# A change to a kernel

A Trainium2 kernel in raw Bass. Each change is traced through the code before it is run; then its result is given, and at the end why.

## The inputs

From the reference program:

~~~python
D_MODEL = 1024
BATCH = 1
SEQ = 256
DEPTH = 2
N_MIXERS = 2
N_A_LAYERS = (DEPTH + 1) // 2
N_B_LAYERS = DEPTH // 2
GLA_HEADS = 4
GLA_DK = (D_MODEL // 2) // GLA_HEADS
GLA_DV = D_MODEL // GLA_HEADS
GLA_GATE_RANK = 16
GLA_GATE_NORM = 16.0
GLA_CHUNK = 64
GLA_QK = GLA_HEADS * GLA_DK
GLA_V = GLA_HEADS * GLA_DV
GLA_IN = 2 * GLA_QK + 2 * GLA_V + 2 * GLA_GATE_RANK
DIFF_HEADS = 8
DIFF_DH = D_MODEL // DIFF_HEADS // 2
DIFF_QK = DIFF_HEADS * 2 * DIFF_DH
DIFF_V = DIFF_HEADS * 2 * DIFF_DH
DIFF_IN = 2 * DIFF_QK + DIFF_V
Q_BLOCK = 128
REL_BUCKETS = 32
REL_MAX_DIST = 128
D_FF = 2816
EPS = 1e-6
DEPTH_2 = 1
CTX_LEN = 256
GRID_W = 64
ATT_HEADS = 8
ATT_KV_HEADS = 2
ATT_GROUP = ATT_HEADS // ATT_KV_HEADS
ATT_HEAD_DIM = 64
WINDOW = 128
ATT_BLOCK = 128
ROPE_BASE = 10000.0
ROPE_AXIS_DIM = ATT_HEAD_DIM // 2
ML_HEADS = 4
ML_V_DIM = 128
ML_QK_DIM = 64
ML_CHUNK = 64
ML_CONV = 3
ATT_WIDTH = ATT_HEADS * ATT_HEAD_DIM
ATT_KV_WIDTH = ATT_KV_HEADS * ATT_HEAD_DIM
def setup_inputs(seed=0):
    out = dict(first_inputs(seed))
    for name, value in second_inputs(seed + 1).items():
        if name != "x":
            out[name + "_2"] = value
    return out
def setup_inputs(seed=0):
    import zlib
    import numpy as np
    out = dict(_drawn_inputs(seed))
    spreads = {}
    factors = {'gla_o_norm_g': 4.17,
     'diff_qk_norm_g': 4.176,
     'diff_subln_g': 6.499,
     'g_pre_mix_2': 5.955,
     'attn_sink_2': 8.0,
     'g_mlstm_out_2': 36.857,
     'g_post_mix_2': 18.347,
     'g_pre_ffn_2': 10.892,
     'g_post_ffn_2': 19.326}
    for name, (base, spread) in spreads.items():
        noise = np.random.default_rng([zlib.crc32(name.encode()), seed]).standard_normal(out[name].shape)
        drawn = base * np.exp(spread * noise) if base else spread * noise
        out[name] = __import__('jax').numpy.asarray(drawn.astype(out[name].dtype))
    for name, factor in factors.items():
        out[name] = (out[name] * factor).astype(out[name].dtype)
    return out
~~~

## The kernel

This version passes the check below. Parts that the changes do not touch are left out, as marked.

~~~python
from contextlib import ExitStack
import numpy as np
import concourse.bass as bass
from concourse import mybir
F32 = mybir.dt.float32
F32R = mybir.dt.float32r
U8 = mybir.dt.uint8
ALU = mybir.AluOpType
ACT = mybir.ActivationFunctionType
AX = mybir.AxisListType
P = 128
S = 256
D = 1024
KT = D // P
TT = S // P
FF = 2816
EPS = 1e-6
UC = 256
# ... lines 19 to 21 left out
GH, GDK, GDV, GRANK = 4, 128, 256, 16
# ... lines 23 to 25 left out
AH, AKV, AHD, ATG = 8, 2, 64, 4
# ... lines 27 to 42 left out
def build_blocks(nc, A, C, out, stages=ALL_STAGES, scratch=None):
# ... lines 44 to 53 left out
    with ctx:
# ... lines 55 to 57 left out
        def sem(name):
            if name not in sems:
                sems[name] = ctx.enter_context(nc.semaphore(name))
            return sems[name]
# ... lines 62 to 65 left out
        h_hi, h_lo = h_both[:, :, 0, :], h_both[:, :, 1, :]
# ... lines 67 to 71 left out
        ident = sb("ident", [P, P])
# ... lines 73 to 100 left out
        acc = ctx.enter_context(nc.psum_tensor("acc", [P, TT, D], F32))
        banks = ctx.enter_context(nc.psum_tensor("banks", [P, 4, 512], F32))
        bank = [banks[:, n, :] for n in range(4)]
# ... lines 104 to 111 left out
        def load_rows_of_pairs(sp, u, rows):
            slot = u % RING
            sp.wait_ge(sem("unit_split"), u - RING + 1)
# ... lines 115 to 117 left out
        def load_unit(sp, u, source):
            slot = u % RING
            if u >= RING:
                sp.wait_ge(sem("unit_split"), u - RING + 1)
# ... lines 122 to 124 left out
        def split_hi(eng, u):
            slot = u % RING
            eng.wait_ge(sem(f"unit_landed{slot}"), landed(u))
            if u >= RING:
                eng.wait_ge(sem("unit_used"), u - RING + 1)
            eng.activation(w_hi[:, slot, :], w_raw[:, slot, :], ACT.Copy).then_inc(sem("unit_hi"), 1)
        def split_lo(eng, u):
            slot = u % RING
            eng.wait_ge(sem("unit_hi"), u + 1)
            eng.tensor_tensor(w_lo[:, slot, :], w_raw[:, slot, :], w_hi[:, slot, :].bitcast(F32),
                              ALU.subtract).then_inc(sem("unit_split"), 1)
# ... lines 136 to 142 left out
        def transposed_columns(pe, u, outs, tok, n_tok, h_wait=None, col0=0):
            pe.wait_ge(sem("unit_split"), u + 1)
            hi, lo = as_columns(w_hi, u), as_columns(w_lo, u)
            for ct, o in enumerate(outs):
                c = slice(col0 + ct * P, col0 + (ct + 1) * P)
                for k in range(KT):
                    if h_wait is not None and ct == 0:
                        pe.wait_ge(sem("h_ready"), h_wait + k + 1)
# ... lines 151 to 154 left out
        def natural_columns(pe, u, outs, tok, h_wait=None, n_cols=UC):
            pe.wait_ge(sem("unit_split"), u + 1)
            hi, lo = as_columns(w_hi, u), as_columns(w_lo, u)
            for t, o in enumerate(outs):
                r = slice(tok + t * P, tok + (t + 1) * P)
                for k in range(KT):
                    if h_wait is not None and k % 2 == 0:
                        pe.wait_ge(sem("h_ready"), h_wait + t * KT + k + 2)
# ... lines 163 to 165 left out
        def row_quarter(pe, u, left, t, half, first, last):
            hi, lo = as_rows(w_hi, u), as_rows(w_lo, u)
            c, r = slice(half * 512, half * 512 + 512), slice(t * P, (t + 1) * P)
            for k in range(2):
                a = left(k)
                for n, (x, w) in enumerate(((a[0], hi), (a[0], lo), (a[1], hi))):
                    mm = pe.matmul(acc[:, t, c], x[:, r], w[:, k, c], start=first and k + n == 0,
                                   stop=last and k + n == 3)
            return mm
        def add_rows(pe, u, left, first):
            pe.wait_ge(sem("unit_split"), u + 1)
            for t in range(TT):
                for half in range(2):
                    mm = row_quarter(pe, u, left, t, half, first, False)
            mm.then_inc(sem("unit_used"), 1)
        def last_rows(pe, name, left, ready):
            u = base[name] + n_stage_units(name) - 2
            following = next_stage(name)
            ready(0)
            pe.wait_ge(sem("unit_split"), u + 1)
            for half in range(2):
                row_quarter(pe, u, left(0), 0, half, False, False)
            ready(1)
            pe.wait_ge(sem("unit_split"), u + 2)
            for half in range(2):
                row_quarter(pe, u + 1, left(1), 0, half, False, True).then_inc(sem("quarter_summed"), 1)
            row_quarter(pe, u, left(0), 1, 0, False, False)
            row_quarter(pe, u, left(0), 1, 1, False, False).then_inc(sem("unit_used"), 1)
            row_quarter(pe, u + 1, left(1), 1, 0, False, True).then_inc(sem("quarter_summed"), 1)
            if following and name not in POST_STAGES:
                norm_turn(pe, following, 0)
            row_quarter(pe, u + 1, left(1), 1, 1, False, True).then_inc(sem("unit_used"), 1)
            if following and name in POST_STAGES:
                norm_turn(pe, following, 0)
                keep_warm(pe, 20)
# ... lines 201 to 207 left out
        def h_ready_before(name):
            return sum({"gla": 3 * KT, "diff": 3 * KT, "mix": 4 * KT}.get(n, 2 * KT) for n in stages[:index[name]])
# ... lines 210 to 231 left out
        def norm_low(dve, name, t, pairs):
            _, n, h0, tok, g, mod = stage_norm(name)
            c = slice(tok + t * P, tok + (t + 1) * P)
            for pair in pairs:
                dve.wait_ge(sem("h_hi_ready"), h0 + t * KT + 2 * pair + 2)
                for k in (2 * pair, 2 * pair + 1):
                    if mod is None:
                        dve.scalar_tensor_tensor(h_lo[:, k, c], norm_place(t, k), g(k), h_hi[:, k, c].bitcast(F32),
                                                 ALU.mult, ALU.subtract).then_inc(sem("h_ready"), 1)
# ... lines 241 to 243 left out
                if mod is not None:
                    ks = slice(2 * pair, 2 * pair + 2)
                    dve.wait_ge(sem("h_full_ready"), KT + 2 * KT * (mods_before(n) - 1) + t * KT + 2 * pair + 2)
                    dve.tensor_tensor(h_lo[:, ks, c], h_full[:, ks, t * P:(t + 1) * P], h_hi[:, ks, c].bitcast(F32),
                                      ALU.subtract).then_inc(sem("h_ready"), 2)
# ... lines 249 to 263 left out
        def norm_high(eng, name, t, pairs):
            _, _, _, tok, g, mod = stage_norm(name)
            for pair in pairs:
                eng.wait_ge(sem("norm_turned"), norm_turned(name, t, pair))
                for k in (2 * pair, 2 * pair + 1):
                    out_ = h_hi[:, k, tok + t * P:tok + (t + 1) * P]
                    if mod is None:
                        eng.activation(out_, norm_place(t, k), ACT.Copy, scale=g(k)).then_inc(sem("h_hi_ready"), 1)
                    else:
                        eng.activation(out_, norm_place(t, k), ACT.Identity, bias=mod[:, 1, k:k + 1],
                                       scale=mod[:, 0, k:k + 1]).then_inc(sem("h_hi_ready"), 1)
# ... lines 275 to 290 left out
        def norm_turn(pe, name, t):
            h0 = stage_norm(name)[2]
            for k in range(KT):
                if k % 4 == 0:
                    pe.wait_ge(sem("norm_scaled"), 4 * stage_norm(name)[1] + 2 * t + k // 4 + 1)
                if t and k in (4, 6):
                    pe.wait_ge(sem("h_ready"), h0 + k + 2)
                pe.transpose(norm_place(t, k), xn[:, t, k * P:(k + 1) * P], ident[:, :]).then_inc(sem("norm_turned"), 1)
# ... lines 299 to 349 left out
        def ffn_scalar(eng, name):
# ... lines 351 to 353 left out
            for i in range(NI):
                if i == 0:
                    split_hi(eng, ffn_unit(name, 1, "gate"))
                eng.wait_ge(sem("unit_used"), ffn_unit(name, i, "gate") + 1)
                if i + steps > 0:
                    eng.wait_ge(sem("act_ready"), i + steps)
                eng.activation(silu_tiles, summands(GATE)[1], ACT.Copy).then_inc(sem("gate_low"), 1)
# ... lines 361 to 364 left out
                if i < NI - 1:
                    eng.wait_ge(sem("unit_used"), ffn_unit(name, i, "up") + 1)
                    if i + steps > 0:
                        eng.wait_ge(sem("act_lo_ready"), i + steps)
                    eng.activation(act_tiles, summands(UP)[1], ACT.Copy).then_inc(sem("up_low"), 1)
                    split_hi(eng, ffn_unit(name, i + 1, "up"))
                eng.wait_ge(sem("act_ready"), i + steps + 1)
                if i >= 1 and not act_apart(name, i):
                    eng.wait_ge(sem("unit_used"), ffn_unit(name, i - 1, "down") + 1)
                eng.activation(act_pair(name, i)[0], act_tiles, ACT.Copy).then_inc(sem("act_hi_ready"), 1)
# ... lines 375 to 385 left out
        def ffn_vector(eng, name):
# ... lines 387 to 389 left out
            for i in range(NI):
# ... lines 391 to 405 left out
                else:
                    eng.wait_ge(sem("unit_used"), ffn_unit(name, i, "up") + 1)
# ... lines 408 to 413 left out
                hi, lo = act_pair(name, i)
                eng.tensor_tensor(lo, act_tiles, hi.bitcast(F32), ALU.subtract).then_inc(sem("act_lo_ready"), 1)
# ... lines 416 to 437 left out
        def residual(eng, name, t, half, scale):
            if (t, half) == (TT - 1, 1):
                eng.wait_ge(sem("unit_used"), base[name] + n_stage_units(name))
# ... lines 441 to 445 left out
        def ffn_tensor(pe, name):
            steps = index_ffn[name] * NI
            h0 = h_ready_before(name)
            def first_columns():
# ... lines 450 to 452 left out
                def high(side, t, k):
                    w, c = as_columns(w_hi, units[side]), slice(t * P, (t + 1) * P)
                    for ct, o in enumerate(outs(side)):
                        pe.matmul(o[:, :, c], w[:, k, ct * P:(ct + 1) * P], h_both[:, k, :, S + t * P:S + (t + 1) * P],
                                  start=t + k == 0, stop=False)
# ... lines 458 to 460 left out
                for k in range(ahead):
                    if k % 2 == 0:
                        pe.wait_ge(sem("h_ready"), h0 + k + 2)
# ... lines 464 to 474 left out
                for k in range(KT):
                    if k % 2 == 0:
                        pe.wait_ge(sem("h_ready"), h0 + KT + k + 2)
                    for side in range(2):
                        high(side, 1, k)
                for side, u in enumerate(units):
                    pe.wait_ge(sem("unit_split"), u + 1)
# ... lines 482 to 486 left out
                    last.then_inc(sem("unit_used"), 1)
            def hidden_columns(u, at):
                hi, lo = as_columns(w_hi, u), as_columns(w_lo, u)
                t = slice(S, 2 * S)
                outs = [banks[:, at + ct, :].rearrange("p (a b) -> p a b", a=2) for ct in range(2)]
                def high(ct, k):
                    return pe.matmul(outs[ct], hi[:, k, ct * P:(ct + 1) * P], h_both[:, k, :, t], start=k == 0,
                                     stop=k == KT - 1)
# ... lines 495 to 498 left out
                pe.wait_ge(sem("unit_split"), u + 1)
# ... lines 500 to 505 left out
            def hidden_tiles(i):
                hi, lo = act_pair(name, i)
# ... lines 508 to 513 left out
            for i in range(1, NI):
                pe.wait_ge(sem("gate_summed"), steps + i)
                hidden_columns(ffn_unit(name, i, "gate"), GATE).then_inc(sem("unit_used"), 1)
# ... lines 517 to 519 left out
                if i < NI - 1:
                    hidden_columns(ffn_unit(name, i, "up"), UP).then_inc(sem("unit_used"), 1)
# ... lines 522 to 525 left out
                else:
                    transposed_columns(pe, ffn_unit(name, i, "up"), [bank[UP][:, 0:S], bank[UP + 1][:, 0:S]], S, S)\
                        .then_inc(sem("unit_used"), 1)
# ... lines 529 to 531 left out
            def ready(n):
                pe.wait_ge(sem("act_lo_ready"), steps + NI - 1 + n)
                if n == 0 and with_ada and name in ADA_STAGES[1:]:
                    pe.wait_ge(sem("gate_summed"), steps + NI)
                    ada_fold_tensor(pe, ADA_STAGES.index(name))
# ... lines 537 to 543 left out
        N_GLA_IN = 13
        GLA_COPIES = ("gate0_0", "gate0_1", "lr", "q0", "q1", "k0", "k1", "value0_0", "value0_1", "value1_0", "value1_1",
                      "gate1_0", "gate1_1")
        def gla_has(what):
            return GLA_COPIES.index(what) + 1
# ... lines 549 to 552 left out
        gla_queries_back, gla_queries = (region(QUERIES_AT + n * GH * S, GH * S) for n in range(2))
        gla_keys, gla_keys_back = (region(KEYS_AT + n * GH * S, GH * S) for n in range(2))
        gla_keys_joined = region(9216, GH * S)
        gla_abs = region(6144, 2, GH * S)
        gla_q = region(8192, GH, S)
        gla_k = region(KEYS_AT, GH, S)
# ... lines 559 to 561 left out
        gla_s = region(14336, 2, 2, GH * P)
# ... lines 563 to 565 left out
        gla_o = region(2048, TT, D)
        gla_junk = region(6144, TT, D)
        def gla_totals(d, level):
            n = GH * S >> level
            return region(TOTALS_AT + 2 * GH * S * d + 2 * (GH * S - n), n)
        def gla_halves(at, m, h, t):
            start = arena[:, at + h * S + t * P:at + h * S + (t + 1) * P]
            return bass.AP(start.tensor, start.offset, [[arena_cols, P], [2 * m, P // (2 * m)], [m + GH * S, 2], [1, m]])
        def gla_sync(sp, name):
# ... lines 575 to 587 left out
            for n in range(4):
                load_unit(sp, u + N_GLA_IN + n, wo[:, n])
# ... lines 590 to 596 left out
        def gla_scalar(eng, name):
            u = base[name]
            def used(n):
                eng.wait_ge(sem("unit_used"), gla_unit_done(n))
# ... lines 601 to 605 left out
            def gate_tile(pair, t):
                pair_done(pair, t)
                dst = gla_g1[:, t, :] if pair else gla_gates[t][:, :]
                eng.activation(dst, pair_bank(pair)[t], ACT.Silu).then_inc(sem("gla_copied"), 1)
            def value_tile(pair, t):
                pair_done(pair, t)
                c = slice((pair - 1) * 2 * UC, pair * 2 * UC)
                eng.activation(gla_v[:, t, c], pair_bank(pair)[t], ACT.Copy).then_inc(sem("gla_copied"), 1)
            def copied(n):
                used(n)
                b = bank[3 - (n - GLA_LR) % 2]
                if n == GLA_LR:
                    eng.activation(gla_lr[0:32, :], b[96:128, 0:S], ACT.Copy).then_inc(sem("gla_copied"), 1)
# ... lines 619 to 623 left out
                if not queries:
                    eng.activation(gla_keys_back[:, c], b[:, :], ACT.Copy)
                eng.activation(dst[:, c], b[:, :], ACT.Copy, scale=(GDK ** -0.5 if queries else 1.0))\
                    .then_inc(sem("gla_copied"), 1)
            def joined(level):
                eng.wait_ge(sem("gla_keys_doubled"), level)
                m = 1 << level
                for b, weighted in ((0, gla_keys), (1, gla_keys_back)):
                    c = slice(b * m, (b + 1) * m)
                    last = eng.activation(gla_blocks(gla_keys_joined, m)[:, :, c], gla_blocks(weighted, m)[:, :, c], ACT.Copy)
                last.then_inc(sem("gla_joined"), 1)
            split_hi(eng, u + 2)
            gate_tile(0, 0)
            split_hi(eng, u + 3)
            gate_tile(0, 1)
            split_hi(eng, u + 4)
            copied(GLA_LR)
            split_hi(eng, u + 5)
# ... lines 642 to 648 left out
            split_hi(eng, u + 6)
            for d in range(2):
                eng.wait_ge(sem("gla_abs"), 4 * d + 4)
                eng.activation(gla_abs[:, d, :], gla_abs[:, d, :], ACT.Exp, scale=-1.0).then_inc(sem("gla_exp"), 1)
# ... lines 653 to 656 left out
            split_hi(eng, u + 7)
            for d in range(2):
                eng.wait_ge(sem("gla_log_decay"), d + 1)
                eng.activation(gla_totals(d, 0), gla_la[:, d, :], ACT.Exp, scale=1.0 / GNORM)\
                    .then_inc(sem("gla_decay"), 1)
            copied(GLA_K)
            split_hi(eng, u + 8)
            copied(GLA_K + 1)
            split_hi(eng, u + 9)
            joined(1)
            split_hi(eng, u + 10)
# ... lines 668 to 670 left out
            split_hi(eng, u + 11)
            value_tile(1, 1)
            joined(4)
            split_hi(eng, u + 12)
            joined(5)
            value_tile(2, 0)
            joined(6)
            split_hi(eng, u + 13)
            value_tile(2, 1)
            split_hi(eng, u + 14)
            gate_tile(3, 0)
            for t in range(TT):
                for h in range(GH):
                    if h % 2 == 0:
                        eng.wait_ge(sem("gla_out"), 2 * t + h // 2 + 1)
                    n = GH * t + h
# ... lines 687 to 704 stand in the diff
                m = 1 << level
                eng.wait_ge(sem("gla_scores"), level + 1)
                eng.wait_ge(sem("gla_totals"), 2 * level)
                def half(weighted, d, b):
                    totals = gla_totals(d, level).rearrange("p (n b) -> p n b", b=2)
                    part = gla_blocks(weighted, m)[:, :, b * m:(b + 1) * m]
                    other = totals[:, :, 1 - b:2 - b].broadcast_to([P, GH * S // (2 * m), m])
                    return eng.tensor_tensor(part, part, other, ALU.mult)
                half(gla_keys, 0, 0)
                half(gla_keys_back, 1, 1).then_inc(sem("gla_keys_doubled"), 1)
                half(gla_queries, 0, 1)
                half(gla_queries_back, 1, 0).then_inc(sem("gla_weighted"), 1)
            def kept(level):
                if level < GLEVELS - 1:
                    eng.wait_ge(sem("gla_scores"), level + 1)
                    for t in range(TT):
                        eng.wait_ge(sem("gla_kept"), 2 * level + t + 1)
                        eng.copy_predicated(gla_s[:, t, t, :].rearrange("p (h i) -> p h i", h=GH),
                                            level_mask[:, level:level + 1, :].broadcast_to([P, GH, P]),
                                            acc_bank[2 * (level % 2) + t].rearrange("p (h i) -> p h i", h=GH))\
# ... lines 725 to 740 left out
            for d in range(2):
                eng.wait_ge(sem("gla_softplus"), d + 1)
                eng.wait_ge(sem("gla_min"), 4 * d + 4)
                eng.tensor_tensor(gla_la[:, d, :], gla_la[:, d, :], gla_abs[:, d, :], ALU.subtract)\
                    .then_inc(sem("gla_log_decay"), 1)
            split_lo(eng, u + 7)
            eng.wait_ge(sem("gla_copied"), gla_has("q1"))
# ... lines 748 to 752 left out
            split_lo(eng, u + 8)
            split_lo(eng, u + 9)
            eng.wait_ge(sem("masks_ready"), 1)
            eng.wait_ge(sem("gla_own"), 1)
            for t in range(TT):
                eng.tensor_copy(gla_s[:, t, t, :], bank[t][:, :]).then_inc(sem("gla_kept"), 1)
            for level in range(GLEVELS):
                if level < GLEVELS - 1:
                    doubled(level)
                kept(level)
                if level in (1, 2):
                    split_lo(eng, u + 9 + level)
# ... lines 765 to 787 stand in the diff
        def gla_pool(pool, name):
            for level in range(GLEVELS - 2):
                for d in range(2):
                    if level == 0:
                        pool.wait_ge(sem("gla_decay"), d + 1)
                    else:
                        pool.wait_ge(sem("gla_totals"), 2 * (level - 1) + d + 1)
                    totals = gla_totals(d, level).rearrange("p (n b) -> p n b", b=2)
                    pool.tensor_tensor(gla_totals(d, level + 1).unsqueeze(2), totals[:, :, 0:1], totals[:, :, 1:2],
                                       ALU.mult).then_inc(sem("gla_totals"), 1)
            for t in range(TT):
                c = slice(GH * t, GH * (t + 1))
                pool.wait_ge(sem("gla_squares"), GH * (t + 1))
                pool.tensor_scalar(mean_sq[:, c], ssq[:, c], 1.0 / GDV, EPS, ALU.mult, ALU.add)\
                    .then_inc(sem("mean_ready"), 1)
                mean_wait(pool)
                pool.tensor_tensor(rstd[:, c], mean_sq[:, c], minus_half[:, c], ALU.pow).then_inc(sem("gla_rstd"), 1)
# ... lines 805 to 819 stand in the diff
                eng.wait_ge(sem("mixer_transposed"), 4 * mixers_before(name) + b + 1)
                scale = scale_of(b) if scale_of else 1.0
                eng.activation(h_hi[:, 2 * b:2 * b + 2, S:2 * S], bank[b][:, :].rearrange("p (k t) -> p k t", k=2),
                               ACT.Copy, scale=scale).then_inc(sem("h_hi_ready"), 2)
        def mixer_split_vector(eng, name, scale_of=None, pairs=range(4)):
            h0 = h_ready_before(name) + 2 * KT
            for b in pairs:
                eng.wait_ge(sem("h_hi_ready"), h0 + 2 * b + 2)
                scale = scale_of(b) if scale_of else 1.0
                eng.scalar_tensor_tensor(h_lo[:, 2 * b:2 * b + 2, S:2 * S],
# ... lines 830 to 843 stand in the diff
            def pair_product(n, k, t, h, low):
                w = (w_lo if low else w_hi)[:, (u + n) % RING, :].rearrange("p (k c) -> p k c", k=4)
                pair, deep = (0, n) if n < GLA_LR else (1 + (n - GLA_PAIRS) // 2, (n - GLA_PAIRS) % 2)
                kk = 4 * deep + k
                last = kk == KT - 1 and (low if pair == 0 and t == 0 else h is h_lo)
                return pe.matmul(pair_bank(pair)[t], h[:, kk, S + t * P:S + (t + 1) * P], w[:, k, :],
                                 start=kk == 0 and h is h_hi and not low, stop=last)
            def half_unit(n, t):
                pe.wait_ge(sem("unit_split"), u + n + 1)
                for k in range(4):
                    pair_product(n, k, t, h_hi, False)
                    pair_product(n, k, t, h_hi, True)
                    last = pair_product(n, k, t, h_lo, False)
                return last
            def first_pair():
                def arrived(t, pair):
                    pe.wait_ge(sem("h_ready"), h0 + t * KT + 2 * pair + 2)
                pe.wait_ge(sem("unit_split"), u + 1)
                for k in range(4):
                    if k % 2 == 0:
                        arrived(0, k // 2)
                    pair_product(0, k, 0, h_hi, False)
                    pair_product(0, k, 0, h_hi, True)
                    pair_product(0, k, 0, h_lo, False)
                pe.wait_ge(sem("unit_hi"), u + 2)
                for k in range(4):
# ... lines 870 to 873 left out
                    for h in (h_hi, h_lo):
                        pair_product(1, k, 0, h, False)
                pe.wait_ge(sem("unit_split"), u + 2)
                for k in range(4):
                    last = pair_product(1, k, 0, h_hi, True)
                last.then_inc(sem("gla_tile_done"), 1)
                for deep in range(2):
                    for k in range(4):
                        if k % 2 == 0:
                            arrived(1, 2 * deep + k // 2)
                        pair_product(deep, k, 1, h_hi, False)
                        pair_product(deep, k, 1, h_hi, True)
                        last = pair_product(deep, k, 1, h_lo, False)
                    last.then_inc(sem("unit_used"), 1)
            def unit(n):
                b = bank[3 - (n - GLA_LR) % 2]
                if n >= GLA_LR + 2:
                    pe.wait_ge(sem("gla_copied"), gla_has(("lr", "q0", "q1")[n - GLA_LR - 2]))
# ... lines 892 to 895 left out
                last.then_inc(sem("unit_used"), 1)
            def fill(n, t):
                pair, deep = 1 + (n - GLA_PAIRS) // 2, (n - GLA_PAIRS) % 2
                if not deep:
                    if pair == 2:
                        pe.wait_ge(sem("gla_kept"), t + 1)
                    else:
                        pe.wait_ge(sem("gla_copied"), gla_has(f"k{t}" if pair == 1 else f"value0_{t}"))
                last = half_unit(n, t)
                if deep and t == 0:
                    last.then_inc(sem("gla_tile_done"), 1)
                elif t:
                    last.then_inc(sem("unit_used"), 1)
            def scores(level):
# ... lines 910 to 915 left out
                for i in range(TT):
                    for h in range(GH):
# ... lines 918 to 934 left out
            pe.wait_ge(sem("gla_copied"), gla_has("lr"))
# ... lines 936 to 944 left out
            fill(7, 0)
            pe.wait_ge(sem("gla_copied"), gla_has("k1"))
            for t in range(TT):
                for h in range(GH):
# ... lines 949 to 953 left out
            behind = (((7, 1),), ((8, 0),), ((8, 1), (9, 0)), ((9, 1),), ((10, 0),), ((10, 1), (11, 0)), ((11, 1),),
                      ((12, 0),))
            for level in range(GLEVELS):
                scores(level)
                for n, t in behind[level]:
                    fill(n, t)
            for i in range(TT):
                pe.wait_ge(sem("gla_kept"), 2 * GLEVELS + 1 + i)
                for h in range(GH):
                    if i == 0:
                        pe.wait_ge(sem("gla_copied"), gla_has("value0_1" if h < GH // 2 else "value1_1"))
                    for j in range(TT):
                        last = pe.matmul(acc[:, i, h * GDV:(h + 1) * GDV], gla_s[:, j, i, h * P:(h + 1) * P],
# ... lines 967 to 983 stand in the diff
        diff_qkv = region(2048, N_DIFF_IN, TT, UC)
        diff_p = region(2048, 2, 2 * S)
        diff_pt = region(3072, 2, 2 * S)
        diff_o = region(4096, TT, D)
        diff_sq = region(16896, 2, TT * UC)
        diff_q = region(8192, DH, S)
        diff_k = region(10240, DH, S)
        diff_bias = region(12288, DH, TT, S)
        diff_lv = region(16384, 4, DDH)
        diff_dot = region(16640, 2)
        diff_neg_lam = region(16642, 1)
        diff_qg = region(16643, 1)
# ... lines 996 to 1011 left out
        def diff_scalar(eng, name):
            u = base[name]
            split_hi(eng, u + 2)
            def unit(j):
                eng.wait_ge(sem("unit_used"), u + j + 1)
                eng.activation(diff_qkv[:, j, :, :].rearrange("p t c -> p (t c)"), unit_bank(j), ACT.Copy)\
# ... lines 1018 to 1024 left out
                if j < 11:
                    split_hi(eng, u + j + 3)
                if 2 <= j < 6:
# ... lines 1028 to 1030 left out
                    eng.activation(diff_q[:, 2 * n:2 * n + 2, :].rearrange("p h t -> p (h t)"), acc_bank[n], ACT.Copy,
                                   scale=diff_qg[:, :]).then_inc(sem("diff_q_ready"), 1)
            def exps(h):
                for n in range(4):
# ... lines 1035 to 1037 left out
                    eng.activation(e, e, ACT.Exp, bias=diff_max[:, h, n:n + 1], scale=-1.0, accum_out=diff_sum[:, h, n:n + 1])\
# ... lines 1039 to 1050 left out
            for h in range(DH):
# ... lines 1052 to 1058 left out
                eng.activation(diff_pt[:, h % 2, :], bank[h % 2][:, :], ACT.Copy).then_inc(sem("diff_pt_ready"), 1)
# ... lines 1060 to 1064 left out
            high = lambda *pairs: mixer_split_scalar(eng, name, lambda b: diff_og[:, :], pairs)
            high(0, 1)
            squares(DH - 1)
            split_hi(eng, u + N_DIFF_IN + 2)
            split_hi(eng, u + N_DIFF_IN + 3)
            high(2, 3)
# ... lines 1071 to 1074 left out
        def diff_vector(eng, name):
# ... lines 1076 to 1108 left out
            def logits(h):
# ... lines 1110 to 1112 left out
                for n in range(4):
                    c, t = n // 2, n % 2
                    eng.tensor_tensor_reduce(out=diff_e[:, h % 2, c, t * S:(t + 1) * S],
                                             in0=acc_bank[2 * (h % 2) + c][:, t * S:(t + 1) * S],
                                             in1=diff_bias[:, h, t, :], scale=1.0, scalar=3.0e38, op0=ALU.add,
                                             op1=ALU.min, accum_out=diff_max[:, h, n:n + 1])\
                        .then_inc(sem("diff_maxed"), 1)
            def combine(h):
# ... lines 1121 to 1123 left out
                if h == 0:
                    eng.wait_ge(sem("diff_exp_dots"), 1)
                    eng.scalar_tensor_tensor(diff_neg_lam[:, :], diff_dot[:, 1:2], LAM_INIT, diff_dot[:, 0:1],
                                             ALU.subtract, ALU.subtract).then_inc(sem("diff_lam"), 1)
# ... lines 1128 to 1144 left out
            def normed(b):
                eng.wait_ge(sem("diff_o_rstd"), b + 1)
                for t in range(TT):
                    g = diff_o[:, t, 2 * b * P:(2 * b + 2) * P].rearrange("p (g d) -> p g d", d=P)
                    r = rstd[:, 4 * b + 2 * t:4 * b + 2 * t + 2]
                    ins = eng.tensor_tensor(g, g, r.unsqueeze(2).broadcast_to([P, 2, P]), ALU.mult)
                ins.then_inc(sem("diff_normed"), 1)
# ... lines 1152 to 1174 left out
        def diff_loads(pool, before):
            steps = index_ffn[before] * NI
            pool.wait_ge(sem("strips_stored"), 16)
            for t in range(TT):
                for p in range(0, P, STRIP_COPIES):
                    pool.wait_ge(sem("act_ready"), steps + 2 + t * 4 + p // (2 * STRIP_COPIES))
                    src = bass.AP(scratch.tensor, S - 1 - t * P - p,
                                  [[2 * S - 1, STRIP_COPIES], [P * 2 * S, DH], [1, S]])
                    pool.dma_start(diff_bias[p:p + STRIP_COPIES, :, t, :], src).then_inc(sem("bias_loaded"), 16)
# ... lines 1184 to 1202 left out
        def diff_tensor(pe, name):
            u = base[name]
            h0 = h_ready_before(name)
            def unit(j):
# ... lines 1207 to 1209 left out
                natural_columns(pe, u + j, [b[:, 0:UC], b[:, UC:2 * UC]], S).then_inc(sem("unit_used"), 1)
            def first_unit(t):
                pe.wait_ge(sem("unit_split"), u + 1)
                return natural_columns(pe, u, [unit_bank(0)[:, t * UC:(t + 1) * UC]], S + t * P, h0 + t * KT)
            def second_unit_high_first():
                hi, lo, o = as_columns(w_hi, u + 1), as_columns(w_lo, u + 1), unit_bank(1)[:, 0:UC]
# ... lines 1216 to 1219 left out
                pe.wait_ge(sem("unit_split"), u + 2)
                for k in range(KT):
                    pe.matmul(o, h_hi[:, k, S:S + P], lo[:, k, :], start=False, stop=k == KT - 1)
            def turned(n):
                pe.wait_ge(sem("diff_scaled"), n + 1)
                if n >= 4:
                    pe.wait_ge(sem("diff_q_ready"), n - 3)
                for hh in range(2):
                    for t in range(TT):
                        c = hh * S + t * P
                        last = pe.transpose(acc_bank[n % 4][:, c:c + P], diff_qkv[:, n, t, hh * P:(hh + 1) * P],
                                            ident[:, :])
                last.then_inc(sem("diff_transposed"), 1)
# ... lines 1233 to 1244 left out
            def last_unit_part(part):
                j = N_DIFF_IN - 1
                hi, lo, o = as_columns(w_hi, u + j), as_columns(w_lo, u + j), unit_bank(j)
                if part == 0:
                    pe.wait_ge(sem("unit_split"), u + j + 1)
# ... lines 1250 to 1256 left out
                if part == 5:
                    last.then_inc(sem("unit_used"), 1)
# ... lines 1259 to 1289 left out
            first_unit(1).then_inc(sem("unit_used"), 1)
            natural_columns(pe, u + 1, [unit_bank(1)[:, UC:2 * UC]], S + P).then_inc(sem("unit_used"), 1)
# ... lines 1292 to 1299 left out
            def out_turned(b):
                pe.wait_ge(sem("diff_normed"), b + 1)
                pe.wait_ge(sem("diff_o_copied"), DH - 1 + b // 2)
                for k in range(2):
                    for t in range(TT):
                        kk = 2 * b + k
                        last = pe.transpose(bank[b][:, k * S + t * P:k * S + (t + 1) * P],
                                            diff_o[:, t, kk * P:(kk + 1) * P], ident[:, :])
                last.then_inc(sem("mixer_transposed"), 1)
            def tiles(n):
                return lambda k: (h_hi[:, 2 * n + k, S:2 * S], h_lo[:, 2 * n + k, S:2 * S])
            def ready(n):
                pe.wait_ge(sem("h_ready"), h0 + 2 * KT + 2 * n + 2)
# ... lines 1313 to 1496 left out
        def mix_sync(sp, name):
# ... lines 1498 to 1501 left out
            heads = A["w_out_2"][0, 0:AH * AHD].rearrange("(g n k d) c -> d g n k c", g=AKV, n=2, d=AHD)
# ... lines 1503 to 1507 left out
        def mix_loads(pool, before):
# ... lines 1509 to 1525 left out
            for dst, src in loads:
                pool.dma_start(dst, src).then_inc(sem("mix_loaded"), 16)
# ... lines 1528 to 1538 left out
        def ctx_half_tensor(pe, half):
            n = norms_before("mix")
            pe.wait_ge(sem("norm_scaled"), 4 * n + 4)
            if half:
                pe.wait_ge(sem("h_ready"), h_ready_before("mix") + 4)
# ... lines 1544 to 1548 left out
        def ctx_half_scalar(eng, half):
            m, h0 = mods_before(norms_before("mix")), h_ready_before("mix")
            for k in range(4 * half, 4 * half + 4):
                eng.wait_ge(sem("h_full_ready"), m * KT + k + 1)
                eng.activation(h_hi[:, k, 0:S], h_full[:, k, :], ACT.Copy).then_inc(sem("h_hi_ready"), 1)
        def ctx_half_vector(eng, half):
            n, h0, mod = norms_before("mix"), h_ready_before("mix"), ada_col[:, 1]
            def low(k):
                eng.wait_ge(sem("h_hi_ready"), h0 + k + 1)
                eng.tensor_tensor(h_lo[:, k, 0:S], h_full[:, k, :], h_hi[:, k, 0:S].bitcast(F32), ALU.subtract)\
                    .then_inc(sem("h_ready"), 1)
# ... lines 1560 to 1601 left out
        def mix_scalar(eng, name):
            u = base[name]
            split_hi(eng, u + 2)
            def after(n):
                split_hi(eng, u + n + 3)
                eng.wait_ge(sem("unit_used"), u + n + 1)
            def keep(what, dst, src):
                eng.activation(dst, src, ACT.Copy).then_inc(sem("mix_copied"), 1)
# ... lines 1610 to 1638 left out
            eng.activation(att_kt[:, :], acc_bank[2], ACT.Copy).then_inc(sem("att_k_ready"), 1)
# ... lines 1640 to 1650 left out
            def values(pair):
                if pair % 2:
                    eng.wait_ge(sem("unit_used"), u + MIX_MV + pair // 2 + 1)
                else:
                    eng.wait_ge(sem("ml_pair"), pair // 2 + 1)
                tiles, c = 2 * (pair % 2), (pair // 2) * UC
# ... lines 1657 to 1676 left out
            for h in range(AH):
# ... lines 1678 to 1680 left out
                eng.activation(att_pt[:, h % 2, 0, :], bank[0][:, :], ACT.Copy).then_inc(sem("att_pt0_ready"), 1)
# ... lines 1682 to 1685 left out
                if h == 2:
                    for to, source in ((ml_blocks[:, 0:3 * P], bands[:, 3 * P:6 * P]), (ml_ident, ident[:, :])):
                        eng.activation(to, source, ACT.Copy).then_inc(sem("ml_masks"), 1)
# ... lines 1689 to 1703 left out
            def turned(h):
                eng.wait_ge(sem("ml_c_transposed"), h + 1)
                for t in range(TT):
                    eng.activation(ml_pt[:, t, :], bank[t][:, :], ACT.Copy).then_inc(sem("ml_pt_ready"), 1)
# ... lines 1708 to 1720 left out
            def heads_high(pair):
                eng.wait_ge(sem("mixer_transposed"), 4 * mixers_before(name) + 1 + pair)
                for hh in range(2):
                    k = 4 + 2 * pair + hh
                    eng.activation(h_hi[:, k, 0:S], bank[3][:, hh * S:(hh + 1) * S], ACT.Copy, scale=mix_gain(k))\
                        .then_inc(sem("h_hi_ready"), 1)
            weights(0, 1)
            for b in range(2):
                eng.wait_ge(sem("att_out"), 4 * b + 4)
                eng.activation(h_hi[:, 2 * b:2 * b + 2, 0:S], halves_of(mix_out[:, b, 0:2 * S]), ACT.Copy)\
                    .then_inc(sem("h_hi_ready"), 2)
# ... lines 1732 to 1759 left out
        def post_quarter(eng, name, t, half):
            if (t, half) == (TT - 1, 1):
                eng.wait_ge(sem("unit_used"), post_units(name))
# ... lines 1763 to 1796 left out
        def mix_vector(eng, name):
# ... lines 1798 to 1812 left out
            eng.tensor_tensor(ml_g[0][g8, :], ml_i[g8, :], ml_ff[g8, :], ALU.subtract).then_inc(sem("ml_g_ready"), 1)
            g64 = slice(64, 72)
            eng.wait_ge(sem("ml_sums_ready"), 2)
            eng.tensor_tensor(ml_g[1][g64, :], ml_i[g8, :], ml_f[g8, :], ALU.subtract).then_inc(sem("ml_g_ready"), 1)
# ... lines 1817 to 1823 left out
            turned = backward[:, latent][:, ::-1]
# ... lines 1825 to 1841 left out
            def convolve(n, o, src):
                for tap in range(3):
# ... lines 1844 to 1848 left out
                    else:
                        eng.scalar_tensor_tensor(o, src(tap), w, o, ALU.mult, ALU.add).then_inc(sem("ml_convolved"), 1)
# ... lines 1851 to 1855 left out
            def logits(h):
                for t in range(TT):
# ... lines 1858 to 1861 left out
                    eng.tensor_tensor_reduce(out=halves_of(att_e[:, h % 2, t, :]),
                                             in0=halves_of(acc_bank[2 * (h % 2) + t]), in1=att_mask[t],
                                             scale=AHD ** -0.5, scalar=-3.0e38, op0=ALU.add, op1=ALU.max,
# ... lines 1865 to 1929 left out
            def heads_low(pair):
                eng.wait_ge(sem("h_hi_ready"), h_out + 4 + 2 * pair + 2)
                for hh in range(2):
                    k = 4 + 2 * pair + hh
                    eng.scalar_tensor_tensor(h_lo[:, k, 0:S], bank[3][:, hh * S:(hh + 1) * S], mix_gain(k),
                                             h_hi[:, k, 0:S].bitcast(F32), ALU.mult, ALU.subtract)\
                        .then_inc(sem("h_ready"), 1)
# ... lines 1937 to 1967 left out
            for b in range(2):
                eng.wait_ge(sem("h_hi_ready"), h_out + 2 * b + 2)
                eng.tensor_tensor(h_lo[:, 2 * b:2 * b + 2, 0:S], halves_of(mix_out[:, b, 0:2 * S]),
                                  h_hi[:, 2 * b:2 * b + 2, 0:S].bitcast(F32), ALU.subtract).then_inc(sem("h_ready"), 2)
# ... lines 1972 to 1989 left out
        def mix_tensor(pe, name):
            u, h0 = base[name], h_ready_before(name)
# ... lines 1992 to 1994 left out
            pe.wait_ge(sem("h_ready"), h0 + KT)
            natural_columns(pe, u + MIX_KV, two(bank[0]), 0).then_inc(sem("mix_kv_ctx"), 1)
            norm_turn(pe, name, 1)
            natural_columns(pe, u + MIX_KV, two(bank[1]), S, h_wait=h0 + KT).then_inc(sem("unit_used"), 1)
            transposed_columns(pe, u + MIX_GATES, [acc_bank[2]], 0, 2 * S).then_inc(sem("unit_used"), 1)
            natural_columns(pe, u + MIX_Q, two(acc_bank[3]), S).then_inc(sem("unit_used"), 1)
# ... lines 2001 to 2004 left out
            natural_columns(pe, u + MIX_Q + 1, two(bank[0]), S).then_inc(sem("unit_used"), 1)
            transposed_columns(pe, u + MIX_MK, [bank[1][:, :], bank[2][:, :]], 0, 2 * S).then_inc(sem("unit_used"), 1)
            transposed_columns(pe, u + MIX_MQ, two(acc_bank[1]), S, S).then_inc(sem("unit_used"), 1)
# ... lines 2008 to 2012 left out
            for j, dst in enumerate((acc_bank[3], bank[0])):
                for b in range(2):
                    for t in range(TT):
                        src = att_q[:, t, (2 * j + b) * P:(2 * j + b + 1) * P]
# ... lines 2017 to 2034 left out
                    last.then_inc(sem("unit_used"), 1)
# ... lines 2036 to 2102 left out
                natural_columns(pe, u + MIX_MO + 1, two(bank[3]), S).then_inc(sem("unit_used"), 1)
            def first_gate_part(part):
                v = u + MIX_MO
                hi, lo = as_columns(w_hi, v), as_columns(w_lo, v)
                if part == 0:
                    pe.wait_ge(sem("mix_copied"), copied("mv3"))
                    pe.wait_ge(sem("unit_split"), v + 1)
# ... lines 2110 to 2117 left out
                    last.then_inc(sem("unit_used"), 1)
# ... lines 2119 to 2121 left out
                    pe.wait_ge(sem("h_ready"), h_out + 6)
# ... lines 2123 to 2129 left out
                last.then_inc(sem("mixer_transposed"), 1)
            def tiles(n):
                return lambda k: (h_hi[:, 2 * n + k, 0:S], h_lo[:, 2 * n + k, 0:S])
            def ready(n):
                pe.wait_ge(sem("h_ready"), h_out + 2 * n + 2)
# ... lines 2135 to 2223 left out
            sp.dma_start(ident[:, :], C["ident"]).then_inc(sem("ident_loaded"), 16)
# ... lines 2225 to 2313 left out
        def stage_norm(name):
            n, h0 = norms_before(name), h_ready_before(name)
            if name == "mix":
                n, h0 = n + 1, h0 + KT
# ... lines 2318 to 2426 left out
        def _(sp):
# ... lines 2428 to 2441 left out
        def _(eng):
# ... lines 2443 to 2446 left out
        def _(eng):
# ... lines 2448 to 2451 left out
        def _(pool):
# ... lines 2453 to 2455 left out
        def _(pe):
# ... lines 2457 to 2474 left out
    half, exact = 16, 8
# ... lines 2476 to 2482 left out
    both = np.concatenate([np.zeros((S, S)), window], 1).astype(np.float32)
# ... lines 2484 to 2509 left out
def kernel(**inputs):
# ... lines 2511 to 2514 left out
    for name in INPUTS:
        a = np.ascontiguousarray(inputs[name])
        arrays[f"in_{name}"] = a
        A[name] = nc.dram_tensor(f"in_{name}", a.shape, mybir.dt.from_np(a.dtype), kind="ExternalInput").ap()
# ... lines 2519 to 2521 left out
    scratch = nc.dram_tensor("strips", (DH, P, 2 * S), F32, kind="Internal").ap()
# ... lines 2523 to 2526 left out
~~~

## The check

Each version is built for the chip and then run in the instruction-level simulator with its race detector on. The run must end, and the outputs must be finite and agree with the reference within bounds. A version can fail by a data race, a semaphore race, a deadlock, NaN or inf, wrong values, a read of memory that it has not written, or a refusal by the build. The simulator fills memory that was never written with NaN and refuses most reads of bytes that still belong to an earlier tile. The race detector takes semaphore waits and drains, with what follows from them, as order. Queue order serves between TensorE's matmuls and transposes, except in the row-tile case below; on another engine it does not order a compute instruction's write after an earlier compute instruction's read, whatever the distance. It also counts as data races, when nothing orders them, two engines on one PSUM bank and 32-partition quadrant, reads included; two matmuls from different row tiles of one tiling mode into one bank and quadrant; and two Pool instructions in which different Q7 cores both read or both write the same 16 partitions, the cores being counted from each operand's start partition. A wait on an engine's compute instruction covers its earlier compute instructions. Most reads of SBUF or PSUM bytes last written under another tensor's name are refused, padding included.

## Change 1, to the kernel above

~~~diff
--- before.py
+++ after.py
@@ -687,18 +687,25 @@
                     eng.activation(gla_junk[:, t, h * S:(h + 1) * S], acc[:, t, h * GDV:(h + 1) * GDV], ACT.Square,
                                    accum_out=ssq[:, n:n + 1])\
                         .then_inc(sem("gla_squares"), 1)
+            def high(t):
+                for half in range(2):
+                    eng.wait_ge(sem("mixer_transposed"), 4 * mixers_before(name) + 2 * t + half + 1)
+                    for odd in range(2):
+                        src, hi, _ = gla_turned(t, half, odd)
+                        eng.activation(hi, src, ACT.Copy, scale=gla_gain(odd)).then_inc(sem("h_hi_ready"), 1)
+            high(0)
             gate_tile(3, 1)
-            for k in range(KT):
-                if k % 2 == 0:
-                    eng.wait_ge(sem("mixer_transposed"), 4 * mixers_before(name) + k // 2 + 1)
-                eng.activation(h_hi[:, k, S:2 * S], bank[k // 2][:, (k % 2) * S:(k % 2 + 1) * S], ACT.Copy,
-                               scale=gla_gain(k)).then_inc(sem("h_hi_ready"), 1)
-                if k == 3:
-                    split_hi(eng, u + 15)
+            split_hi(eng, u + 15)
+            high(1)
             split_hi(eng, u + 16)
             border_scalar(eng, name)
         def gla_gain(k):
             return cols[:, COL_GLAG + k % 2:COL_GLAG + k % 2 + 1]
+        def gla_turned(t, half, odd):
+            k = 4 * half + odd
+            src = bank[2 * t + half][:, :].rearrange("p (k c) -> p k c", k=4)[:, odd:4:2]
+            c = slice(S + t * P, S + (t + 1) * P)
+            return src, h_hi[:, k:4 * half + 4:2, c], h_lo[:, k:4 * half + 4:2, c]
         def gla_vector(eng, name):
             u = base[name]
             def doubled(level):
@@ -765,23 +772,29 @@
                 elif level in (4, 5):
                     split_lo(eng, u + 8 + level)
             split_lo(eng, u + 14)
-            for t in range(TT):
+            h0 = h_ready_before(name) + 2 * KT
+            def normed(t, heads):
                 eng.wait_ge(sem("gla_rstd"), t + 1)
-                eng.wait_ge(sem("gla_copied"), gla_has(f"gate1_{t}"))
-                for h in range(GH):
+                for h in heads:
+                    if h == GH // 2:
+                        eng.wait_ge(sem("gla_copied"), gla_has(f"gate1_{t}"))
                     c = slice(h * GDV, (h + 1) * GDV)
                     n = t * GH + h
                     half = slice((h % 2) * GDV, (h % 2 + 1) * GDV)
                     gate = gla_gates[t][:, half] if h < 2 else gla_g1[:, t, half]
                     eng.scalar_tensor_tensor(gla_o[:, t, c], acc[:, t, c], rstd[:, n:n + 1], gate,
                                              ALU.mult, ALU.mult).then_inc(sem("gla_normed"), 1)
-            h0 = h_ready_before(name) + 2 * KT
-            for k in range(KT):
-                if k % 2 == 0:
-                    eng.wait_ge(sem("h_hi_ready"), h0 + k + 2)
-                eng.scalar_tensor_tensor(h_lo[:, k, S:2 * S], bank[k // 2][:, (k % 2) * S:(k % 2 + 1) * S], gla_gain(k),
-                                         h_hi[:, k, S:2 * S].bitcast(F32), ALU.mult, ALU.subtract)\
-                    .then_inc(sem("h_ready"), 1)
+            def low(t):
+                for half in range(2):
+                    eng.wait_ge(sem("h_hi_ready"), h0 + 4 * t + 2 * half + 2)
+                    for odd in range(2):
+                        src, hi, lo = gla_turned(t, half, odd)
+                        eng.scalar_tensor_tensor(lo, src, gla_gain(odd), hi.bitcast(F32), ALU.mult, ALU.subtract)\
+                            .then_inc(sem("h_ready"), 1)
+            normed(0, range(GH))
+            low(0)
+            normed(1, range(GH))
+            low(1)
             split_lo(eng, u + 15)
             split_lo(eng, u + 16)
             border_vector(eng, name, 1.0)
@@ -805,15 +818,6 @@
             border_pool(pool, name)
         def mixers_before(name):
             return sum(n in ("gla", "diff", "mix") for n in stages[:index[name]])
-        def mixer_transpose(pe, name, src, ready):
-            ready()
-            for b in range(4):
-                for k in range(2):
-                    for t in range(TT):
-                        kk = 2 * b + k
-                        last = pe.transpose(bank[b][:, k * S + t * P:k * S + (t + 1) * P],
-                                            src[:, t, kk * P:(kk + 1) * P], ident[:, :])
-                last.then_inc(sem("mixer_transposed"), 1)
         def mixer_split_scalar(eng, name, scale_of=None, pairs=range(4)):
             h0 = h_ready_before(name) + 2 * KT
             for b in pairs:
@@ -830,14 +834,6 @@
                                          bank[b][:, :].rearrange("p (k t) -> p k t", k=2), scale,
                                          h_hi[:, 2 * b:2 * b + 2, S:2 * S].bitcast(F32), ALU.mult,
                                          ALU.subtract).then_inc(sem("h_ready"), 2)
-        def mixer_project(pe, name, u):
-            h0 = h_ready_before(name) + 2 * KT
-            def tiles(n):
-                return lambda k: (h_hi[:, 2 * n + k, S:2 * S], h_lo[:, 2 * n + k, S:2 * S])
-            for n in range(2):
-                pe.wait_ge(sem("h_ready"), h0 + 2 * n + 2)
-                add_rows(pe, u + n, tiles(n), n == 0)
-            last_rows(pe, name, lambda n: tiles(2 + n), lambda n: pe.wait_ge(sem("h_ready"), h0 + 2 * (2 + n) + 2))
         def gla_tensor(pe, name):
             u = base[name]
             h0 = h_ready_before(name)
@@ -967,17 +963,42 @@
                                          gla_v[:, j, h * GDV:(h + 1) * GDV], start=j == 0, stop=j == 1)
                     if h % 2:
                         last.then_inc(sem("gla_out"), 1)
-            fill(12, 1)
-            for t in range(TT):
+            def last_gate(ks):
+                for k in ks:
+                    pair_product(12, k, 1, h_hi, False)
+                    pair_product(12, k, 1, h_hi, True)
+                    last = pair_product(12, k, 1, h_lo, False)
+                return last
+            def turned(t):
                 pe.wait_ge(sem("gla_normed"), GH * (t + 1))
-                for k in range(KT):
-                    if (t, k) == (0, 6):
-                        pe.wait_ge(sem("gla_copied"), gla_has("gate1_1"))
-                    last = pe.transpose(bank[k // 2][:, (k % 2) * S + t * P:(k % 2) * S + (t + 1) * P],
-                                        gla_o[:, t, k * P:(k + 1) * P], ident[:, :])
-                    if t == TT - 1 and k % 2:
-                        last.then_inc(sem("mixer_transposed"), 1)
-            mixer_project(pe, name, u + N_GLA_IN)
+                for half in range(2):
+                    for k in range(4):
+                        kk = 4 * half + k
+                        last = pe.transpose(bank[2 * t + half][:, k * P:(k + 1) * P], gla_o[:, t, kk * P:(kk + 1) * P],
+                                            ident[:, :])
+                    last.then_inc(sem("mixer_transposed"), 1)
+            def tiles(n):
+                return lambda k: (h_hi[:, 2 * n + k, S:2 * S], h_lo[:, 2 * n + k, S:2 * S])
+            def ready(n, t):
+                pe.wait_ge(sem("h_ready"), h0 + 2 * KT + 4 * t + 2 * (n // 2) + 2)
+            def project_rows(n, t):
+                ready(n, t)
+                pe.wait_ge(sem("unit_split"), u + N_GLA_IN + n + 1)
+                for half in range(2):
+                    mm = row_quarter(pe, u + N_GLA_IN + n, tiles(n), t, half, n == 0, False)
+                if t == TT - 1:
+                    mm.then_inc(sem("unit_used"), 1)
+            pe.wait_ge(sem("unit_split"), u + 13)
+            last_gate(range(1))
+            turned(0)
+            last_gate(range(1, 4)).then_inc(sem("unit_used"), 1)
+            project_rows(0, 0)
+            pe.wait_ge(sem("gla_copied"), gla_has("gate1_1"))
+            turned(1)
+            project_rows(1, 0)
+            project_rows(0, 1)
+            project_rows(1, 1)
+            last_rows(pe, name, lambda n: tiles(2 + n), lambda n: ready(2 + n, 1))
         N_DIFF_IN = 12
         STRIP_COPIES = 16
         diff_e = region(0, 2, 2, 2 * S)
~~~

### Trace

1. The hunks, in order.
 - gla_scalar: the eight per-k copies become `high(0)`, `gate_tile(3, 1)`, `split_hi(u + 15)`, `high(1)`. They touch banks 0-3, h_hi, `mixer_transposed` and `h_hi_ready`. `gla_turned(t, half, odd)` is new and gives strided views.
 - gla_vector: `normed(0)`, `low(0)`, `normed(1)`, `low(1)`. The gate1 wait moves to h == 2. It touches acc, gla_o, h_lo and `h_ready`.
 - `mixer_transpose` and `mixer_project` are removed.
 - gla_tensor: `fill(12, 1)` is cut into `last_gate(range(1))` and `last_gate(range(1, 4))` around `turned(0)`. Transposes go to `bank[2 * t + half]`. `project_rows(n, t)` replaces `add_rows` for units u+13 and u+14.

2. Views. `turned` puts kk = 4*half + k at bank columns k*128. `gla_turned` takes positions `odd:4:2`, and h_hi rows `k:4*half+4:2` with k = 4*half + odd. For half 0, odd 1: positions 1,3 and rows 1,3. For half 1, odd 0: positions 0,2 and rows 4,6. All sides are [128, 2, 128] and lie inside their tensors. The gain depends on k % 2, which is `odd`. Each ACTIVATE and each `scalar_tensor_tensor` has one PSUM tensor input and writes SBUF in 4-byte elements. Steps are along the free dimension only. Legal.

3. `mixer_transposed`. The increments are t=0: 1, 2 and t=1: 3, 4. `high` waits for 2t + half + 1, which is 1, 2, 3, 4 above the base. The stage total stays 4, so `mixers_before` holds.

4. `h_hi_ready` and `h_ready`. Each `high(t)` gives 2 * 2 = 4 and each `low(t)` gives 4, together 8 = KT as before. `low` waits for h0 + 4t + 2*half + 2: 2, 4, 6, 8. Each value needs both copies of that half. On the PE, h0 is `h_ready_before(name)` without 2*KT, and `ready` adds it: for n=0,1 t=0 it needs 2, rows 0-3 of tile 0; n=0,1 t=1 needs 6; n=2,3 needs 8. `tiles(n)` reads rows 2n and 2n+1, so n//2 is the right half. `last_rows` reads tiles 2 and 3 for both t behind 8, which covers t=0 too.

5. Does `high(0)` overwrite h that the remaining gate products still read? `pair_product(12, k, 1, ...)` reads rows 4-7, columns S+128 to S+256. `high(0)` and `low(0)` write columns S to S+128. The strided rows do not touch the other tile's columns; the bytes are disjoint. Earlier PE reads of tile 0 (`fill(12, 0)`) precede the transpose that increments `mixer_transposed`. PE matmuls complete in program order by the Trainium skill's TensorE page. `high(1)` follows increments 3 and 4, issued after `last_gate`. Closed.

6. Banks 0 and 1 at `turned(0)`. Pair 2 fills them, since its fill waits for `gla_kept` t + 1 and those copies read `bank[t]`. Their readers are `value_tile(2, 0)` and `(2, 1)`. Before its i=0 products for h >= 2 the PE waits for `value1_1`, so both reads are over.

7. Banks 2 and 3. The q/k/lr units use `bank[3 - (n - GLA_LR) % 2]`, and pair 3 waits on `value0_t` as pair 1's readers, so it holds banks 2 and 3 (`pair_bank` is left out; the old wait before k = 6, bank 3, fits). `turned(0)` leaves both alone while the group in bank 3 is open. A transpose start clears written-bits only in its own bank, so the accumulation resumes correctly: row 4 before, 5-7 after, stop at kk = 7 with h_lo. `turned(1)` waits for `gate1_1`, which is copy 13, the last; gate1_0 came before it. Closed.

8. Bank sharing. `low(0)` half 0 reads bank 0 after both scalar copies of it; the scalar engine then reads bank 1 and the PE has left bank 0. Half 1 is the same with bank 1. Scalar gate_tile reads bank 3 only after `unit_used` for unit 12 (`pair_done` is left out; the increment is on the last product). For t=1, banks 2 and 3 repeat the pattern.

9. acc. `project_rows(0, 0)` starts groups in acc[:, 0, 0:512] and [512:1024]. Vector `normed(0)` read them before `low(0)`, and scalar squares of t=0 lie before `gla_rstd` 1; the PE comes behind both through `h_ready`. Meanwhile `normed(1)` reads acc[:, 1], other banks. `project_rows(0, 1)` waits for 6, so after `normed(1)`. start is set once per acc bank, for n == 0, k + n == 0. Later units accumulate, and t=0 and t=1 occupy separate banks. Closed.

10. The moved gate wait. Heads 0 and 1 use `gla_gates[t]`, written by early scalar copies. `gla_rstd` t+1 comes from Pool after `gla_squares` 4(t+1), after those copies. Heads 2 and 3 use `gla_g1[:, t, half]` behind `gate1_t`. gla_o is written after the same `gla_rstd` wait, hence after `gla_out` for that t. Later heads are ordered by the vector's own wait.

11. Deadlock round. Vector `normed(0)` needs squares 4 and gate1_0, both before `high(0)` on the scalar queue. PE: `last_gate(range(1))` needs unit_split u+13, `turned(0)` needs normed 4. Scalar `high(0)` then finishes. `last_gate(1..3)` gives unit_used u+13, so `gate_tile(3, 1)` runs. Vector `low(0)` needs only `high(0)`, and feeds `project_rows(0, 0)`. `normed(1)` needs copy 13; `turned(1)` needs normed 8. No cycle so far.

12. Ring. `split_hi(u + 15)` now stands before `high(1)` and waits for unit_used u + 16 - RING. Is RING 2 possible, which would need u+14, given only after `high(1)`? The value is left out. With RING 2, `split_hi(u + 10)` would need unit 8 used, which `behind` puts after scores(2), while later joined levels stand behind that split on the scalar queue; the passing schedule thus points to RING >= 3. Then u+13 suffices, already met by `gate_tile(3, 1)`. `split_hi(u + 16)` needs at most u+14, given by `project_rows(0, 1)` after `low(1)` half 0, which needs only `high(1)`. Its slot's unit u+13 has been read for both t by then.

13. Unit counts. unit_used rises at unit 12 to u+13, at `project_rows(0, 1)` to u+14, at `(1, 1)` to u+15, then twice in `last_rows`. In program order u+13's last read precedes its increment, and the t=0 reads precede too. unit_split u+14 and u+15 for n=0,1 come from the level-5 split and `split_lo(u + 14)`, both before `normed(0)`. `last_rows` waits for u+16 and u+17, split after `low(1)`, without depending on `last_rows`.

14. Removed helpers. diff and mix show their own transposes, `tiles` and `ready`; a call in left-out lines cannot be checked, but none is printed. `mixer_split_scalar` stays. `norm_turn` inside `last_rows` follows `ready(0)`, which now needs all 8 h_ready, so every read of banks 0-3 by `low` is over.

15. No fault was found. The riskiest new access is `high(0)` overwriting tile 0 of h_hi while `last_gate` still reads h_hi; the column slice `c = slice(S + t * P, S + (t + 1) * P)` against the products' t = 1 closes it. The next is the ring wait at `split_hi(u + 15)`, which rests on the left-out RING being at least 3. The forecast is a pass.

Verdict before the run: it passes the check (chance of passing: 89 in 100).

### Result

The version passed the check.

## Why change 1 passed

A near version failed with a data race:

~~~text
PsumBankConflict: PSUM bank conflict (core 0): DVE READ(banks) and the earlier Activation READ(banks) both use PSUM bank 4, partitions 0-31, and nothing orders them: the earlier instruction is Activation instruction #189 and engine DVE is only synchronized with Activation instructions through #188.
Prior Instruction I-954 : ACT Activation out=[dt.float32r@h_both_set+1280:[[8192, 128], [2048, 2], [1, 128]]] in=[dt.float32@banks_set+128:[[2048, 128], [256, 2], [1, 128]], 0, dt.float32@cols_set+124:[[125, 128], [1, 1]], 0] func=ActivationFunctionType.Copy  update:S[h_hi_ready]++1
[cut]
~~~

From that version to this one:

~~~diff
--- before.py
+++ after.py
@@ -787,6 +787,6 @@
             def low(t):
                 for half in range(2):
+                    eng.wait_ge(sem("h_hi_ready"), h0 + 4 * t + 2 * half + 2)
                     for odd in range(2):
-                        eng.wait_ge(sem("h_hi_ready"), h0 + 4 * t + 2 * half + odd + 1)
                         src, hi, lo = gla_turned(t, half, odd)
                         eng.scalar_tensor_tensor(lo, src, gla_gain(odd), hi.bitcast(F32), ALU.mult, ALU.subtract)\
~~~

`high(t)` and `low(t)` read the same bank through `gla_turned`: the Activation engine copies positions 0 and 2, then 1 and 3, and the Vector engine subtracts from the same views. Two reads of one PSUM bank and quadrant by two engines collide, whatever the columns. The check states this, and the Trainium skill's PSUM page reports it as measured.

In `low`, `eng.wait_ge(sem("h_hi_ready"), h0 + 4 * t + 2 * half + 2)` now stands before the loop over `odd`, so both Activation reads of a bank are complete before the first Vector read.

The near version waited for `h0 + 4 * t + 2 * half + odd + 1`. For t=0, half=0, odd=0 that is h0 + 1, met by the first copy alone. The second copy was still unordered. The message shows it: the Activation input `banks_set+128` with step 256 and count 2 is odd=1 of t=0, half=0, and its output `h_both_set+1280` is row 1 at column S. The Vector engine was synchronized only through #188, and the copy was #189. PSUM bank 4 is `bank[0]`, because `acc` fills the four banks before it. At odd=1 the two waits are equal (h0 + 2), so only the first read of each half was exposed.

On a chip. No chip run of this version is shown, and a pass in the simulator leaves that open.

The trace in hindsight. The forecast was right. Steps 4 and 8 decided it: "Each value needs both copies of that half", and `low(0)` reads bank 0 "after both scalar copies of it". Recounted, the waits are 2, 4, 6 and 8 above `h0`, and each half adds two increments. The last step named `high(0)` over `h_hi` as the riskiest access, but the near run points to this bank sharing. Steps 7, 8, 12 and 14 rested partly on left-out lines: `pair_bank`, `pair_done`, the value of RING, and calls to the removed helpers. The pass settles for the checker that the ring wait causes no deadlock and that no missing helper is called; it does not show the value of RING.

To carry over. When two engines read one PSUM bank through strided halves, check that the second engine's first wait covers all of the first engine's reads of that bank, not only the read that produced its own operand.
